# A change to a kernel

A Trainium2 kernel in raw Bass. Each change is traced through the code before it is run; then its result is given, and at the end why.

## The inputs

From the reference program:

~~~python
D_MODEL = 1024
BATCH = 1
SEQ = 256
DEPTH = 2
DEC_BATCH = 8
DEC_SEQ = 1
PAST_LEN = 1024
PAGE_SIZE = 128
N_EVEN = (DEPTH + 1) // 2
N_ODD = DEPTH // 2
MIX_WIDTH = D_MODEL
CONV_CH = MIX_WIDTH // 2
CONV_GROUPS = 8
CONV_W = 3
SGU_CH = MIX_WIDTH // 2
SGU_GROUPS = 4
SGU_GROUP_CH = SGU_CH // SGU_GROUPS
CHUNK = 128
N_HEADS = 16
HEAD_DIM = MIX_WIDTH // N_HEADS
N_KV_HEADS = 4
GROUP = N_HEADS // N_KV_HEADS
ROPE_DIM = HEAD_DIM // 4
ROPE_THETA = 500000.0
IDX_HEADS = 8
IDX_DIM = 64
IDX_ROPE_DIM = IDX_DIM // 4
TOPK_MAX = 256
Q_BLOCK = 64
D_FF = 256 * ((8 * D_MODEL // 3 + 255) // 256)
N_EXPERTS = 8
TOP_K = 2
D_EXPERT = D_MODEL
ALPHA = (2 * DEPTH) ** 0.25
BETA = (8 * DEPTH) ** -0.25
LN_EPS = 1e-5
EVEN_IN = 3 * CONV_CH + 2 * SGU_CH
EVEN_SPLITS = [CONV_CH, 2 * CONV_CH, 3 * CONV_CH, 3 * CONV_CH + SGU_CH]
Q_END = N_HEADS * HEAD_DIM
K_END = Q_END + N_KV_HEADS * HEAD_DIM
V_END = K_END + N_KV_HEADS * HEAD_DIM
QI_END = V_END + IDX_HEADS * IDX_DIM
~~~

The reference program's inputs, by name, type and shape:

~~~text
x_prompt: float32 [1, 256, 1024]
x_sample: float32 [8, 1, 1024]
cache_k: float32 [1, 80, 128, 4, 64]
cache_v: float32 [1, 80, 128, 4, 64]
cache_kidx: float32 [1, 80, 128, 64]
state_conv: float32 [1, 8, 2, 512]
page_table: int32 [8, 8]
ln1_g: float32 [2, 1024]
ln1_b: float32 [2, 1024]
ln2_g: float32 [2, 1024]
ln2_b: float32 [2, 1024]
w_in_even: float32 [1, 1024, 2560]
conv_w: float32 [1, 3, 512]
sgu_ln_g: float32 [1, 512]
sgu_ln_b: float32 [1, 512]
sgu_w: float32 [1, 4, 128, 128]
sgu_b: float32 [1, 4, 128]
w_out_even: float32 [1, 1024, 1024]
ffn_w1: float32 [1, 1024, 2816]
ffn_w3: float32 [1, 1024, 2816]
ffn_w2: float32 [1, 2816, 1024]
w_in_odd: float32 [1, 1024, 2120]
w_out_odd: float32 [1, 1024, 1024]
router_w: float32 [1, 1024, 8]
router_b: float32 [1, 8]
moe_w1: float32 [1, 8, 1024, 1024]
moe_w3: float32 [1, 8, 1024, 1024]
moe_w2: float32 [1, 8, 1024, 1024]
~~~

## The kernel

This version passes the check below. Parts that the changes do not touch are left out, as marked.

~~~python
from contextlib import ExitStack
import numpy as np
import concourse.bass as bass
from concourse import mybir
F32 = mybir.dt.float32
I32 = mybir.dt.int32
U32 = mybir.dt.uint32
ALU = mybir.AluOpType
ACT = mybir.ActivationFunctionType
AX = mybir.AxisListType.X
P = 128
D = 1024
KD = D // P
TP, TS = 256, 8
T = TP + TS
# ... lines 16 to 18 left out
NE = 8
CAP = 96
WIDE = 128
ROUNDS = -(-(TP + TS) // CAP)
MAXP = NE + 6
PAST, PAGE = 1024, 128
NPOOL = 80
NPG = PAST // PAGE
# ... lines 27 to 37 left out
class Count:
    def __init__(self, sem):
        self.sem, self.base, self.k, self.phase = sem, 0, 0, 0
    def inc(self, ins, by=1):
        ins.then_inc(self.sem, by)
        self.k += by
        return self.base + self.k
    def enter(self, i, per):
        self.start, self.per = self.base + self.k, per
        self.base, self.k, self.phase = self.start + i * per, 0, self.start
    def leave(self, n):
        assert self.k == self.per, (self.k, self.per)
        self.base, self.k = 0, self.start + n * self.per
        self.phase = 0
# ... lines 52 to 58 stand in the diff
        ctx.enter_context(nc.allow_non_contiguous_dma(reason="small tables and packed vectors"))
        def sb(name, shape, dt=F32):
            return ctx.enter_context(nc.sbuf_tensor(name, shape, dt))
        def sem(name):
            return ctx.enter_context(nc.semaphore(name))
        slot = [sb(f"slot{i}", [P, 4096]) for i in range(NSLOT)]
        xw = sb("xw", [P, KD, T + 2])
        rw = sb("rw", [P, KD, T + 2])
        xT, rT = xw[:, :, 0:T], rw[:, :, 0:T]
        sqT = sb("sqT", [P, KD, T])
        hT = sb("hT", [P, KF, T])
        yT = sb("yT", [P, KD, T])
        scr = sb("scr", [P, 6144])
# ... lines 72 to 81 left out
        silu = sb("silu", [P, 2, T])
        eps = sb("eps", [P, 1])
        w00 = sb("w00", [P, 2, 4])
        idx = sb("idx", [P, 1, NPG], I32)
        idxf = sb("idxf", [P, NPG])
# ... lines 87 to 94 left out
        digit = sb("digit", [P, 8], I32)
        key = sb("key", [P, 4], I32)
# ... lines 97 to 99 left out
        mxi = sb("mxi", [P, 3, 8], U32)
# ... lines 101 to 110 left out
        rowk = sb("rowk", [P, 3, 2], I32)
# ... lines 112 to 115 left out
        npass = sb("npass", [1, 1], I32)
# ... lines 117 to 119 left out
        iotac = sb("iotac", [P, CAP])
        qlist = sb("qlist", [1, 16], I32)
# ... lines 122 to 127 left out
        before = square[:, 3, :]
        all1 = square[:, 4, :]
        ps = [ctx.enter_context(nc.psum_tensor(f"ps{i}", [P, 512], F32)) for i in range(8)]
        zext = scr[:, 0:4 * 258].rearrange("p (c t) -> p c t", c=4)
        vtok = scr[:, 1040:2064].rearrange("p (t c) -> p t c", t=2)
        wsT = scr[:, 3072:3584].rearrange("p (g i) -> p g i", g=4)
        stT = scr[:, 4096:4160].rearrange("p (c n) -> p c n", c=4)
        str_ = scr[0:16, 4160:4672]
        zlast = scr[:, 4672:4712].rearrange("p (c n) -> p c n", c=4)
        zrow = scr[0:10, 4736:5248]
        vrow = scr[0:8, 5248:5760]
        cst = scr[:, 5760:5760 + 256]
        css = scr[:, 6016:6024]
        rel = [scr[:, 512 * i:512 * i + 512].rearrange("p (h s) -> p h s", h=2) for i in range(2)]
        sc = scr[:, 1024:1536].rearrange("p (t s) -> p t s", t=2)
        work = scr[:, 1536:2048].rearrange("p (t s) -> p t s", t=2)
        S = [a.rearrange("p (u h s) -> p u h s", u=2, h=2)
             for a in (scr[:, 2048:3072], scr[:, 3072:4096], hT[:, 0:4, :].rearrange("p c t -> p (c t)")[:, 0:1024])]
        PT = [scr[:, a:a + 1024] for a in (4096, 5120, 0)]
        kiraw = scr[:, 0:4096].rearrange("p (b x) -> p b x", b=TS)
        kiT = slot[0][:, :].rearrange("p (b x) -> p b x", b=TS)
        kiw = cache[:, 0:KD * 136].rearrange("p (k n) -> p k n", k=KD)
        X = cache[:, 0:1032]
        qw = cache[:, 1088:1856].rearrange("p (j b w) -> p j b w", j=2, b=TS)
        relB = scr[:, 2048:3088]
        wm = scr[:, 3088:3600].rearrange("p (s m) -> p s m", s=4)
        wrow = scr[0:8, 3600:3728]
# ... lines 155 to 166 left out
        places = [flat2(rw)[:, 0:2048], slot[2][:, 0:2048], flat2(sqT)[:, 0:2048], slot[2][:, 2048:4096],
                  slot[0][:, 0:2048], slot[3][:, 0:2048], slot[0][:, 2048:4096], slot[3][:, 2048:4096]]
        KT = [a.rearrange("p (g j x) -> p g j x", g=NPG, j=2) for a in places]
        stage = [cache[:, :], flat2(yT)[:, 0:2048]]
        vraw = places
        flat = lambda a: a[:].rearrange("p c t -> p (c t)")
        xrow = flat(hT)[:, 0:3072].rearrange("p (t d) -> p t d", t=3)
        xgT = flat(hT)[:, 3072:4096]
        hTs = flat(hT)[:, 4096:5120].rearrange("p (t h q) -> p t h q", t=4, h=2)
        hmid = flat(yT)[:, 1024:2048].rearrange("p (t n) -> p t n", t=4)
# ... lines 177 to 182 stand in the diff
                                          for a in (442, 448, 454, 464, 472))
        lfin = spare[:, 500:516]
        sgate = spare[0:8, 520:584].rearrange("p (k s) -> p k s", k=2)
        lgb = spare[:, 584:1096].rearrange("p (a n) -> p a n", a=2)
        shareT = spare[:, 1100:1100 + 288]
        ys = spare[:, 1400:1656]
        hTl = flat(hT)[:, 4096:4096 + 8 * 64].rearrange("p (h j s) -> p h j s", h=2, j=4)
        olast = flat(yT)[:, 0:CH]
        orow = flat(yT)[:, 0:1024].rearrange("p (t n) -> p t n", t=4)
        sel = scr[:, 0:3 * CAP].rearrange("p (t s) -> p t s", t=3)
        over_f, over_p = scr[:, 800:816], scr[:, 816:832]
        far1, far2 = scr[:, 960:968], scr[:, 968:976]
        keyed, rank, basew, slack = (scr[:, 976 + 8 * a:984 + 8 * a] for a in range(4))
        over96 = scr[:, 1008:1009]
        of_rank = scr[:, 1664:1728].rearrange("p (e r) -> p e r", e=NE)
        looked = scr[:, 1728:1856].rearrange("p (a e r) -> p a e r", a=2, e=NE)
        larger = scr[:, 1088:1152].rearrange("p (a e) -> p a e", a=NE)
        at_pass = scr[0:1, 1152:1176]
        listed = scr[0:1, 1216:1232]
        match = scr[0:1, 1232:1616].rearrange("p (i q) -> p i q", i=16)
        beyond = scr[:, 1040:1064].rearrange("p (t e) -> p t e", t=3)
        seventh = scr[:, 2048:6144]
# ... lines 205 to 207 left out
        lsb = silu[:, 0, :]
        gbc = [flat(sqT)[:, D * a:D * a + D] for a in range(2)]
        res = scr[:, :].rearrange("p (t k d) -> p t k d", t=3, k=2)
        silug = silu[:].rearrange("p a t -> p (a t)")[:, 0:512].rearrange("p (a n) -> p a n", a=2)
# ... lines 212 to 251 left out
        route_in, route_done, gate_e = sem("route_in"), sem("route_done"), sem("gate_e")
        xt_t, xt_copied, rows_stored = sem("xt_t"), sem("xt_copied"), sem("rows_stored")
        passes_stored = sem("passes_stored")
        wr_ready, wr_t, wr_copied = sem("wr_ready"), sem("wr_t"), sem("wr_copied")
        part_read, tvar_done, tstd_done, tscale_done = sem("part_read"), sem("tvar_done"), sem("tstd_done"), sem("tscale_done")
        l_done, l_copied, xhat_done = sem("l_done"), sem("l_copied"), sem("xhat_done")
        chosen, counted, passes_ready = sem("chosen"), sem("counted"), sem("passes_ready")
        sel_ready, sel_done, sel_copied = sem("sel_ready"), sem("sel_done"), sem("sel_copied")
        xg_in, rowk_ready, gb_in = sem("xg_in"), sem("rowk_ready"), sem("gb_in")
        list_ready, xq_t, xq_copied = sem("list_ready"), sem("xq_t"), sem("xq_copied")
        k_used, m_used, w13_done, w2_done = sem("k_used"), sem("m_used"), sem("w13_done"), sem("w2_done")
# ... lines 263 to 268 stand in the diff
            sem("even_stored"), sem("state_stored"), sem("kv_stored"), sem("y_stored"))
        dchain, tchain = sem("dchain"), sem("tchain")
        block = ctx.enter_context(nc.Block())
        S_EIN, S_EOUT, S_UP, S_UPLAST = (0, 1, 2, 3, 4), (5, 0), (1, 2, 3, 4, 5), 0
        S_DOWN, S_OIN, S_OOUT = (1, 2, 3, 4), (5, None, 1, 2, 3), (4, 5)
        EIN_ORDER = (4, 1, 2, 3, 0)
        TURN = (4, 5, 7)
        G_EIN = 0
        MIX_ORDER = ((0, 0), (1, 0), (0, 1), (1, 1), (1, 2), (0, 2), (1, 3), (0, 3))
        G_MIX = G_EIN + 16
# ... lines 279 to 285 left out
        def tiles_at(i):
            return (0, 3, 6, 8, 12, 14, 16)[i] if isinstance(i, int) else 3 * i - 2
        def rows_at(i):
            return CAP * i if isinstance(i, int) and i < 4 else CAP * i + WIDE - CAP
        def home(s, i):
            return (s - (min(i, 3) if isinstance(i, int) else 3)) % (NSLOT + 1)
# ... lines 292 to 300 left out
        def _(sp):
# ... lines 302 to 331 left out
            with sp.Fori(0, 2) as i:
                for n, s in enumerate(S_UP):
                    sp.wait_ge(group_done, before[n] + i * (G_UP + 4 * (n + 1) - before[n]))
                    a, b = up_views(s)
                    load(s, a, w1[:, :, bass.ds(i * 1280 + n * 256, 256)])
                    load(s, b, w3[:, :, bass.ds(i * 1280 + n * 256, 256)])
# ... lines 338 to 345 left out
            with sp.Fori(0, 2) as i:
                for n, s in enumerate(S_DOWN):
                    sp.wait_ge(group_done, before[n] + i * (G_DOWN + 2 * (n // 2 + 1) - before[n]))
                    load(s, slab(s, 11, 256), w2[:, n % 2, :, bass.ds(i * 512 + (n // 2) * 256, 256)])
            for n, s in enumerate(S_DOWN):
                last[s] = G_DOWN + 4 + 2 * (n // 2 + 1)
            sp.wait_ge(ki_stored, 16 * NPG * 4)
            sp.wait_ge(group_done, G_DOWN)
            sp.dma_start(slot[0][:, :], ki_pages.rearrange("p b g t -> p (b g t)")).then_inc(kit_in, 16)
            for i in range(2):
                sp.wait_ge(page_stored[i], 16 * NPG * TS // 2)
# ... lines 357 to 371 left out
            sp.dma_start(yT[:, 0:2, :].rearrange("p c t -> p (c t)")[:, 0:512], c_mask[:, 0:512]).then_inc(mask_in, 16)
            sp.dma_start(tri, c_mask[:, 512:768]).then_inc(mask_in, 16)
            sp.dma_start(tail[:, 0:682], c_tail[:, :]).then_inc(mask_in, 16)
            def load_keys(b):
                sp.dma_start(places[b], k_pages[b].rearrange("p g x -> p (g x)")).then_inc(k_in[b % 2], 16)
# ... lines 377 to 386 left out
            def load_expert(s, e, i):
                if s < 4:
                    for w, src in enumerate((moe_w1[0], moe_w3[0])):
                        rows = src[bass.ds(e, 1), 256 * s:256 * s + 256, :]
                        load(home(s, i), moe_slab(s, i)[:, :, w, :], rows.rearrange("e (k p) n -> p (e k) n", p=P))
                else:
                    rows = moe_w2[0][bass.ds(e, 1), CH * (s - 4):CH * (s - 4) + CH, :]
# ... lines 394 to 429 left out
            many = sp.value_load(npass[0:1, 0:1], min_val=1, max_val=MAXP - 7)
            sp.wait_ge(list_ready, 1)
            def next_expert(i):
                e = sp.value_load(qlist[0:1, i:i + 1] if isinstance(i, int) else qlist[0:1, bass.ds(i, 1)],
                                  min_val=0, max_val=2 * NE - 1) % NE
                for s in range(NSLOT):
                    if not isinstance(i, int) or i > 3:
# ... lines 437 to 456 left out
        def _(pool):
            pool.memset(ones[:], 1.0 / D).then_inc(pool_consts, 1)
            pool.memset(one8[:], 1.0).then_inc(pool_consts, 1)
            pool.iota(iota24[:], pattern=[[0, 3], [1, 8]], base=0, channel_multiplier=0,
                      allow_small_or_imprecise_dtypes=True).then_inc(pool_consts, 1)
            pool.iota(iotac[:], pattern=[[1, CAP]], base=1, channel_multiplier=0,
                      allow_small_or_imprecise_dtypes=True).then_inc(pool_consts, 1)
            pool.memset(eps[:], EPS).then_inc(pool_consts, 1)
            n = 0
            for dst, src in ((vec[:], vec_cols), (wsT, sgu_w), (stT, state_cols),
                             (flat(hT)[:, 0:512], sgu_b.rearrange("l g i -> l (g i)").to_broadcast([P, 512])),
                             (str_, state_conv[0].rearrange("b w c -> (b w) c")),
                             (w00[:, 0, :], sgu_w[0:1, :, 0].to_broadcast([P, 4])),
                             (w00[:, 1, :], sgu_b[0, :, 0:1].rearrange("g a -> a g").to_broadcast([P, 4]))):
# ... lines 471 to 474 left out
            pool.affine_select(out=wsT, in_=wsT, pattern=[[0, 4], [1, P]], compare_op=ALU.is_ge, fill=0.0,
                               base=0, channel_multiplier=-1).then_inc(causal_w, 1)
            pool.dma_start(conv_s[0, :, 0, :], str_[1:16:2, :]).then_inc(state_stored, 16)
            pool.wait_ge(slab_in[S_EIN[1]], 16)
            pool.dma_start(rope[:], c_rope.rearrange("a p t -> p a t")).then_inc(idx_in, 16)
            pool.dma_start(pick[:], c_pick[0:8, :]).then_inc(idx_in, 16)
            pool.dma_start(sg[:], c_pick[8:9, :].rearrange("a p -> p a")).then_inc(idx_in, 16)
            pool.dma_start(wrt[:], router_w[0].rearrange("(k p) e -> p k e", p=P)).then_inc(idx_in, 16)
            pool.dma_start(wrb[:], router_b).then_inc(idx_in, 16)
            pool.dma_start(comb[:], c_comb[:, 0:NE]).then_inc(idx_in, 16)
            pool.dma_start(by_rank[:], c_comb[:, NE + P:].rearrange("p (a r) -> p a r", a=3)).then_inc(idx_in, 16)
            for pg in range(NPG):
                src = page_table[:, pg:pg + 1].rearrange("b a -> a b").to_broadcast([16, TS])
                pool.dma_start(idx[16 * pg:16 * pg + 16, 0, :], src).then_inc(idx_in, 16)
            pool.dma_start(digit[:], c_digit[:, :]).then_inc(idx_in, 16)
# ... lines 490 to 493 left out
            off = lambda a, b: bass.IndirectOffsetOnAxis(ap=idx[:, a, b:b + 1].bitcast(U32), axis=0)
            def gather_page(b):
                pool.indirect_dma_start(out=stage[b % 2], out_offset=None, in_=krows,
                                        in_offset=off(0, b)).then_inc(page_in[b % 2], 16)
            def gather_v(b):
                pool.indirect_dma_start(out=vraw[b], out_offset=None, in_=vrows,
                                        in_offset=off(0, b)).then_inc(v_in[b % 2], 16)
            def cosine(q, group):
# ... lines 502 to 509 left out
                pool.tensor_tensor(silu[:, q % 2, :], hT[:, n, :], rope[:, 1, :], ALU.mult).then_inc(cosd, 1)
            pool.wait_ge(group_free, G_EOUT)
            for b in range(TS):
                pool.indirect_dma_start(out=kiraw[:, b], out_offset=None, in_=kirows,
                                        in_offset=off(0, b)).then_inc(ki_in, 16)
            gather_page(0)
            pool.wait_ge(ki_in, 16 * TS)
            for half in range(2):
                for g in range(4):
                    row = 16 * (4 * half + g)
                    for r in range(4):
                        pool.dma_start(ki_pages[64 * half + r:64 * half + 64:4, :, g, :],
                                       kiraw[row:row + 16, :, PAGE * r:PAGE * r + PAGE]).then_inc(ki_stored, 16)
            pool.wait_ge(group_done, G_UP)
            for b in range(TS):
                if b + 1 < TS:
                    if b:
                        pool.wait_ge(page_stored[(b - 1) % 2], 16 * NPG * ((b - 1) // 2 + 1))
                    gather_page(b + 1)
                pool.wait_ge(page_in[b % 2], 16 * (b // 2 + 1))
                for g in range(NPG):
                    pool.dma_start(k_pages[b, :, g, :].rearrange("(q r) x -> q r x", r=8),
# ... lines 532 to 539 left out
            def scale_probs(u, half):
# ... lines 541 to 545 left out
                pool.tensor_tensor(row_, row_, stat[:, col:col + 3:2].unsqueeze(2).to_broadcast([P, 2, L]),
# ... lines 547 to 555 left out
            pool.wait_ge(qw_done, 1)
            for u in range(8):
                for half in range(2):
                    scale_probs(u, half)
                    if u < 4:
                        b = 4 * (u % 2) + 2 * half + u // 2
                        pool.wait_ge(k_mm, 4 * (u // 2) + 4)
                        gather_v(b)
            pool.wait_ge(so_done, 1)
            for a, v in enumerate((ln2_g, ln2_b)):
# ... lines 566 to 592 stand in the diff
                    pool.dma_start(rows[:, :, 256 * j:256 * j + 256],
                                   orow[32 * j:32 * j + 32, 0:nt]).then_inc(rows_stored, 16)
            one_pass(0, 3, THIN)
            one_pass(1, 3, WIDE)
            one_pass(2, 2, THIN)
            one_pass(3, 4, THIN)
            one_pass(4, 2)
            one_pass(5, 2)
            pool.wait_ge(passes_ready, 1)
            many = pool.value_load(npass[0:1, 0:1], min_val=1, max_val=MAXP - 7)
            with pool.Fori(6, many + 6) as i:
                one_pass(i, 3)
            pool.wait_ge(rows_stored, 96 + 64 * (many + 6))
            pool.wait_ge(w13_done, tiles_at(many + 6) + 1)
            pool.sem_inc(passes_stored, 1)
            for t in range(3):
                m = P if t < 2 else 8
                for k in range(2):
                    pool.indirect_dma_start(out=res[0:m, t, k, :], out_offset=None, in_=r_rows,
                                            in_offset=bass.IndirectOffsetOnAxis(
                                                ap=rowk[0:m, t, k:k + 1].bitcast(U32), axis=0)).then_inc(res_in[t], 16)
        @block.tensor
        def _(pe):
# ... lines 616 to 618 left out
            def arrived(s, by=16):
                loads[s].k += by
                pe.wait_ge(slab_in[s], loads[s].base + loads[s].k)
            def bank():
                g = done.base + done.k
# ... lines 624 to 658 left out
            def totals():
# ... lines 660 to 662 left out
                pe.matmul(ps[4][:, 0:T], strip[:, 0:1].to_broadcast([P, P]), var[:], start=True, stop=True)
                pe.matmul(ps[5][:, 0:T], strip[:, 1:2].to_broadcast([P, P]), var[:], start=True,
# ... lines 665 to 776 left out
            def rotate(n, g):
# ... lines 778 to 781 left out
                pe.matmul(ps[4][:, 0:T], rot, silu[:, q % 2, :], start=True, stop=True).then_inc(rot_done, 1)
# ... lines 783 to 1023 left out
            pe.wait_ge(xhat_done, 3)
            for u in range(3):
                for t in range(3):
                    m = P if t < 2 else 8
                    for j in range(4):
                        mm = pe.matmul(ps[(3, 3, 7)[u]][32 * j:32 * j + 32, 256 * (u % 2):256 * (u % 2) + 256],
                                       sel[0:m, t, 32 * u:32 * u + 32], xrow[0:m, t, 256 * j:256 * j + 256],
# ... lines 1031 to 1041 left out
            many = pe.value_load(npass[0:1, 0:1], min_val=1, max_val=MAXP - 7)
            def rows_t(cap):
                for a in range(2):
                    for c in range(4):
                        mm = pe.transpose(ps[a][:, cap * c:cap * c + cap], xg[0:cap, P * (4 * a + c):P * (4 * a + c) + P],
                                          square[0:cap, 0, 0:cap])
                    mm.then_inc(xq_t, 1)
            def gate_up(i, nt, cap=None):
                base, cap = tiles_at(i), cap or 32 * nt
                first = isinstance(i, int) and i == 0
                pe.wait_ge(xq_copied, 1 if first else 2 * i + 2)
                for k in range(KD):
# ... lines 1054 to 1057 left out
                    for t in range(nt):
# ... lines 1059 to 1067 left out
            def turn_hidden(i, nt, t):
                base = tiles_at(i)
                turned = (3, 7, 3) if nt < 4 else (2, 3, 2, 3)
                pe.wait_ge(h_done, base + (t + 1 if nt < 4 else max(t + 1, 3 + t % 2)))
                if t >= 2:
                    pe.wait_ge(h_copied, base + t - 1)
# ... lines 1074 to 1076 left out
            def one_pass(i, nt, after):
                base = tiles_at(i)
                def down(t, m):
                    if m % 4 == 0:
                        pe.wait_ge(h_copied, base + t + 1)
                    for j in range(4):
                        mm = pe.matmul(ps[4 + t][32 * j:32 * j + 32, 0:256],
                                       hTs[:, t, m % 2, 32 * (m // 2):32 * (m // 2) + 32],
                                       moe_slab(4 + m // 4, i)[:, m % 4, 256 * j:256 * j + 256], start=(m == 0), stop=(m == KD - 1))
                    return mm
                gate_up(i, nt)
                if not isinstance(i, int) or i:
                    pe.wait_ge(o_free, tiles_at(i))
                turn_hidden(i, nt, 0)
                turn_hidden(i, nt, 1)
                pe.wait_ge(xg_in, 16 * (i + 1))
                rows_t(after)
                arrived(home(4, i))
                for t in range(nt):
                    for m in range(4):
                        mm = down(t, m)
                    if t + 2 < nt:
                        turn_hidden(i, nt, t + 2)
                mm.then_inc(m_used, 1)
                arrived(home(5, i))
                for t in range(nt):
                    for m in range(4, KD):
                        mm = down(t, m)
                    mm.then_inc(w2_done, 1)
            def last_pass(i):
                gate_up(i, 2, CAP)
# ... lines 1108 to 1122 left out
                def own_sum(t):
                    for half in range(2):
                        pe.matmul(bank_of(t, half), ident, xrow[:, t, 512 * half:512 * half + 512], start=True, stop=False)
# ... lines 1126 to 1149 left out
                for n, (lhs, rows) in enumerate(((square[0:8, 0, 0:32], xrow[0:8, 2, :]), (sgate[:, 0, :], res[0:8, 2, 0, :]),
# ... lines 1151 to 1166 left out
            one_pass(0, 3, CAP)
            one_pass(1, 3, THIN)
            one_pass(2, 2, WIDE)
            one_pass(3, 4, THIN)
            one_pass(4, 2, THIN)
            one_pass(5, 2, CAP)
            with pe.Fori(6, many + 6) as i:
                for s in range(NSLOT):
                    loads[home(s, i)].enter(i - 6, 32 if s < 4 else 16)
                one_pass(i, 3, CAP)
# ... lines 1177 to 1180 left out
        def _(act):
            act.wait_ge(first_in, 16)
            act.dma_start(square[:], c_square.rearrange("a p q -> p a q")).then_inc(consts_in, 16)
# ... lines 1184 to 1207 left out
            def silus(m):
                if m < 2:
                    act.wait_ge(fold_done, 2 * m + 1)
                    act.activation(silu[:, m, :], silu[:, m, :], ACT.Silu,
                                   bias=fc[:, 4 * m + 1:4 * m + 2]).then_inc(silu_done, 1)
                    return
                act.wait_ge(group_done, G_UP + 2 * m + 1)
                if m < 4:
                    act.wait_ge(hid_done, m - 1)
                else:
                    act.wait_ge(group_free, G_UP + 2 * m - 2)
                act.activation(silu[:, m % 2, :], ps[(G_UP + 2 * m) % NB][:, 0:T], ACT.Silu).then_inc(silu_done, 1)
            vT = hT[:, 16:20, :]
            squares(4, vT, (group_free, G_EIN))
            act.wait_ge(even_in, 16 * 7)
            act.wait_ge(pool_consts, 5)
            norm(4, vT, vT, V_SG, V_SB)
            act.wait_ge(zeros_ready, 1)
            act.dma_start(r_rows.rearrange("(p a) (c q) -> p (a c) q", p=96, q=512),
# ... lines 1227 to 1232 stand in the diff
                silus(m)
            open_norm(xT, rw, G_DOWN, V_LN2G, V_LN2B)
            def bias_qi(i):
                act.wait_ge(fold_done, 4 + i + 1)
                act.activation(hT[:, QI + i, :], hT[:, QI + i, :], ACT.Identity,
                               bias=fc[:, 2 * i + 1:2 * i + 2]).then_inc(biased, 1)
            norm(KD, xT, xT, V_LN2G, V_LN2B)
            for i in range(4):
                bias_qi(i)
# ... lines 1242 to 1309 left out
            act.activation(gate[:, 3, :], eps[:, 0:1].to_broadcast([P, 3]), ACT.Exp)
# ... lines 1311 to 1334 left out
            act.activation(tstd, eps[:, 0:1].to_broadcast([P, 3]), ACT.Sqrt)
            for c in range(KD):
# ... lines 1337 to 1340 left out
                act.copy(xrow[:, 0:2, P * c:P * c + P],
                         ps[TURN[c % 3]][:, 0:2 * P].rearrange("p (t d) -> p t d", t=2))
                act.copy(xrow[0:8, 2, P * c:P * c + P], ps[TURN[c % 3]][0:8, 2 * P:3 * P]).then_inc(xt_copied, 1)
            act.wait_ge(tvar_done, 3)
            act.activation(tstd, mv[:, :, 1], ACT.Sqrt, bias=eps[:, 0:1]).then_inc(tstd_done, 1)
            act.wait_ge(tscale_done, 1)
            act.wait_ge(xt_copied, KD)
            for t in range(3):
                m = P if t < 2 else 8
                act.activation(xrow[0:m, t, :], xrow[0:m, t, :], ACT.Identity, scale=tscale[0:m, t:t + 1],
                               bias=nbias[0:m, t:t + 1]).then_inc(xhat_done, 1)
            for a in range(2):
                act.wait_ge(sel_done, a + 1)
                act.copy(hmid[:, 2 * a:(2, 3)[a], :].rearrange("p u n -> p (u n)"),
                         ps[(3, 7)[a]][:, 0:(512, 256)[a]]).then_inc(sel_copied, 1)
# ... lines 1356 to 1362 stand in the diff
                for t in range(nt):
                    act.wait_ge(w13_done, base + t + 1)
                    if t >= 2:
                        act.wait_ge(h_done, base + t - 1)
                    act.activation(silug[:, t % 2, :], ps[t][:, 0:256], ACT.Silu).then_inc(gated, 1)
            def one_pass(i, nt):
                base = tiles_at(i)
                turned = (3, 7, 3) if nt < 4 else (2, 3, 2, 3)
                silus_of(i, nt)
                for t in range(nt):
                    act.wait_ge(h_t, base + t + 1)
                    act.copy(hTs[:, t].rearrange("p h q -> p (h q)"), ps[turned[t]][:, 0:256]).then_inc(h_copied, 1)
            one_pass(0, 3)
            one_pass(1, 3)
            one_pass(2, 2)
            one_pass(3, 4)
            one_pass(4, 2)
            one_pass(5, 2)
            with act.Fori(6, many + 6) as i:
                one_pass(i, 3)
            silus_of(many + 6, 2)
            act.activation(tstd, eps[:, 0:1].to_broadcast([P, 3]), ACT.Sqrt)
            base = tiles_at(many + 6)
            for t in range(2):
                act.wait_ge(h_t, base + t + 1)
# ... lines 1388 to 1391 left out
            act.wait_ge(rows_stored, 96 + 64 * (many + 6))
            for half in range(2):
                act.wait_ge(w2_done, base + half + 1)
# ... lines 1395 to 1402 left out
        def _(dve):
# ... lines 1404 to 1411 left out
            def filled(ahead=0):
                dve.wait_ge(group_done, free.base + free.k + 1 + ahead)
# ... lines 1414 to 1468 left out
            V.memset(silu[:], 0.0).then_inc(zeros_ready, 1)
# ... lines 1470 to 1486 left out
            link(V.tensor_scalar(idxf[:], idxf[:], float(PAGE // RUN), sg[:, 0:1], ALU.mult, ALU.add))
            V.tensor_copy(idx[:, 0, :], idxf[:]).then_inc(idx_done, 1)
            per_k = lambda v: vec[:, v:v + KD].unsqueeze(2).to_broadcast([P, KD, NE])
            mark(V.tensor_tensor(wrx[:, :, 0:NE], wrt[:], per_k(V_LN1G + 8), ALU.mult))
            link(V.tensor_tensor(wrt[:], wrt[:], per_k(V_LN1B + 8), ALU.mult))
            V.tensor_reduce(out=wsum[:, 0, :], in_=wrx[:, :, 0:NE].rearrange("p k e -> p e k"), axis=AX, op=ALU.add)
            V.tensor_reduce(out=wsum[:, 1, :], in_=wrt[:].rearrange("p k e -> p e k"), axis=AX, op=ALU.add
# ... lines 1494 to 1519 left out
            for mix, g in MIX_ORDER:
# ... lines 1521 to 1523 left out
                else:
                    mark(V.tensor_scalar(css, hT[:, 16 + g, TP:T], w00[:, 0, g:g + 1], w00[:, 1, g:g + 1],
                                         ALU.mult, ALU.add))
                    link(V.tensor_tensor(cst.rearrange("p (t i) -> p t i", t=2),
                                         b[:, 0:TP].rearrange("p (t i) -> p t i", t=2),
                                         sgb[:, g:g + 1, :].to_broadcast([P, 2, P]), ALU.add))
                    V.tensor_tensor(yT[:, 4 + g, 0:TP], cst, hT[:, 12 + g, 0:TP], ALU.mult)
                    free.inc(V.tensor_tensor(yT[:, 4 + g, TP:T], css, hT[:, 12 + g, TP:T], ALU.mult))
                    dve.wait_ge(group_free, free.k)
            dve.wait_ge(z_t, 1)
            V.tensor_copy(zrow, ps[6][0:10, :]).then_inc(z_copied, 1)
# ... lines 1535 to 1541 stand in the diff
                V.scalar_tensor_tensor(out=hT[:, m, :], in0=hT[:, m, :], scalar=fc[:, 4 * m + 3:4 * m + 4],
                                       in1=silu[:, m, :], op0=ALU.add, op1=ALU.mult).then_inc(hid_done, 1)
            def up_step(c):
                if c == 3:
                    fold(1, hT[:, 0, :])
                if c == 5:
                    fold(2, silu[:, 1, :])
                if c == 6:
                    open_hidden(0)
                if c == 7:
                    fold(3, hT[:, 1, :])
                    open_hidden(1)
            open_norm(rT, silu[:, 0, :], up_step)
            def hidden(m, dst):
                filled(1)
                b = ps[(free.phase + free.k + 1) % NB]
                free.inc(V.tensor_tensor(dst, silu[:, m % 2, :], b[:, 0:T], ALU.mult), 2)
            silus = Count(silu_done)
            silus.k += 2
            for m in range(2, 20):
                silus.k += 1
                dve.wait_ge(silu_done, silus.base + silus.k)
                hidden(m, hT[:, m, :])
            for m in range(2):
                silus.k += 1
                dve.wait_ge(silu_done, silus.base + silus.k)
# ... lines 1568 to 1583 left out
            dve.wait_ge(page_stored[0], 16 * NPG * TS // 2)
# ... lines 1585 to 1588 left out
            V.tensor_copy(wrow.rearrange("h (b q) -> h b q", b=8),
                          wiT[:, TP:T].unsqueeze(2).to_broadcast([8, 8, 16])).then_inc(wrow_done, 1)
# ... lines 1591 to 1602 left out
            V.tensor_tensor(wm, ps[7][:, 64:192].unsqueeze(1).to_broadcast([P, 4, P]), maskw,
# ... lines 1604 to 1668 left out
            def masked_logits(u):
# ... lines 1670 to 1673 left out
                for half in range(2):
# ... lines 1675 to 1678 left out
                    link(V.scalar_tensor_tensor(
                        out=dst, in0=work[:, t:t + 1, 0:L].to_broadcast([P, 2, L]), scalar=NEG,
                        in1=src[:, :].rearrange("p (c s) -> p c s", c=2)[:, :, 0:L],
                        op0=ALU.mult, op1=ALU.add))
                    V.tensor_reduce(out=stat[:, col:col + 3:2], in_=dst, axis=AX, op=ALU.max,
# ... lines 1684 to 1700 left out
            for u in range(8):
# ... lines 1702 to 1714 left out
                if u == 1:
# ... lines 1716 to 1721 left out
                    V.tensor_reduce(out=sst[:, 2:3], in_=SS, axis=AX, op=ALU.max, negate=True).then_inc(smax_done, 1)
# ... lines 1723 to 1737 left out
            def part(c):
                dve.wait_ge(xt_copied, c + 1)
                for t in range(3):
                    m = P if t < 2 else 8
                    ins = V.bn_stats(bnp[0:m, t, 6 * c:6 * c + 6], xrow[0:m, t, P * c:P * c + P])
# ... lines 1743 to 1778 left out
            wide = lambda a: a.unsqueeze(2).to_broadcast([P, 3, 8])
            io = iota8.unsqueeze(1).to_broadcast([P, 3, 8])
# ... lines 1781 to 1789 left out
            V.tensor_tensor(sel, iotac[:].unsqueeze(1).to_broadcast([P, 3, CAP]),
                            place[:, :, 0:1].to_broadcast([P, 3, CAP]), ALU.is_equal).then_inc(sel_ready, 1)
            by_tile = lambda a: a.unsqueeze(1).to_broadcast([P, 3, NE])
# ... lines 1793 to 1795 left out
            link(V.tensor_tensor(larger, keyed.unsqueeze(1).to_broadcast([P, NE, NE]),
                                 keyed.unsqueeze(2).to_broadcast([P, NE, NE]), ALU.is_gt))
            link(V.tensor_reduce(out=rank, in_=larger, axis=AX, op=ALU.add))
            link(V.tensor_tensor(of_rank, iota8.unsqueeze(1).to_broadcast([P, NE, NE]),
                                 rank.unsqueeze(2).to_broadcast([P, NE, NE]), ALU.is_equal))
            for a, dst in enumerate((slack, basew)):
                mark(V.tensor_tensor(looked[:, a], of_rank, by_rank[:, a:a + 1, :].to_broadcast([P, NE, NE]), ALU.mult))
            dve.wait_ge(dchain, chain.k)
            for a, dst in enumerate((slack, basew)):
                mark(V.tensor_reduce(out=dst, in_=looked[:, a], axis=AX, op=ALU.add))
# ... lines 1806 to 1808 left out
            mark(V.tensor_scalar(over_f[:, 0:8], keyed, float(CAP), None, ALU.is_gt))
            link(V.tensor_scalar(over_f[:, 8:16], keyed, 2.0 * CAP, None, ALU.is_gt))
            link(V.tensor_tensor_scan(over_p, over_f, over_f, 0.0, ALU.add, ALU.bypass))
            V.tensor_scalar(npass[:], over_p[0:1, 15:16], 1.0, None, ALU.add).then_inc(passes_ready, 1)
            link(V.tensor_scalar(over96, over_p[:, 15:16], float(CAP), None, ALU.mult))
# ... lines 1814 to 1817 left out
            link(V.scalar_tensor_tensor(out=far1, in0=over_p[:, 0:8], scalar=float(CAP), in1=far2,
                                        op0=ALU.mult, op1=ALU.subtract))
            link(V.tensor_tensor(far2, over_p[:, 8:16], over_p[:, 0:8], ALU.subtract))
            mark(V.tensor_scalar(far1, far1, 6.0 * CAP + (WIDE - CAP) - CAP - 1.0, None, ALU.add))
            link(V.tensor_scalar(far2, far2, float(CAP), float(-CAP), ALU.mult, ALU.add))
            for far, first in ((far1, CAP + 1.0), (far2, 2.0 * CAP + 1.0)):
# ... lines 1824 to 1826 left out
            for k in range(2):
                link(V.tensor_tensor(tmp8b[:], tmp8[:], choice[:, k], ALU.mult))
                link(V.tensor_reduce(out=rowf[:, k, :], in_=tmp8b[:], axis=AX, op=ALU.add))
                ins = V.tensor_copy(rowk[:, :, k], rowf[:, k, :])
            ins.then_inc(rowk_ready, 1)
            def rows_by_channel(banks, base, cap):
                for a in range(2):
                    dve.wait_ge(xq_t, base + a + 1)
# ... lines 1835 to 1839 left out
            link(V.tensor_tensor(looked[0:1, 0], of_rank[0:1], by_rank[0:1, 2:3, :].to_broadcast([1, NE, NE]), ALU.mult))
            link(V.tensor_reduce(out=at_pass[:, 0:8], in_=looked[0:1, 0], axis=AX, op=ALU.add))
# ... lines 1842 to 1845 left out
            link(V.tensor_tensor(match, at_pass.unsqueeze(1).to_broadcast([1, 16, 24]),
                                 iotac[0:1, 0:16].unsqueeze(2).to_broadcast([1, 16, 24]), ALU.is_equal))
            link(V.tensor_tensor(match, match, iota24[0:1, :].unsqueeze(1).to_broadcast([1, 16, 24]), ALU.mult))
            link(V.tensor_reduce(out=listed, in_=match, axis=AX, op=ALU.add))
            V.tensor_copy(qlist[:], listed).then_inc(list_ready, 1)
            dve.wait_ge(xq_t, 2)
            for c in range(KD):
                ins = V.tensor_scalar(xgT[:, CAP * c:CAP * c + CAP].rearrange("p (u s) -> p u s", u=3),
                                      ps[4 + c % 2][:, 0:3 * P].rearrange("p (u j s) -> p j u s", u=3, j=4)[:, c // 2],
                                      vec[:, V_LN1G + 8 + c:V_LN1G + 9 + c], vec[:, V_LN1B + 8 + c:V_LN1B + 9 + c],
                                      ALU.mult, ALU.add)
                if c % 4 == 3:
                    ins.then_inc(xq_copied, 1)
            dve.wait_ge(gate_e, 1)
# ... lines 1860 to 1866 stand in the diff
                    m = P if t < 2 else 8
                    mine, wide_ = xrow[0:m, t, :], gbc[a][0:m]
                    mark(V.scalar_tensor_tensor(out=mine, in0=(mine, wide_)[a], scalar=ALPHA, in1=(wide_, mine)[a],
                                                op0=op0, op1=op1))
                dve.wait_ge(dchain, chain.k)
            def one_pass(i, nt, after):
                base = tiles_at(i)
                for t in range(nt):
                    dve.wait_ge(gated, base + t + 1)
                    V.tensor_tensor(hmid[:, t, :], silug[:, t % 2, :], ps[t][:, 256:512], ALU.mult).then_inc(h_done, 1)
                rows_by_channel((0, 1), 2 * i + 2, after)
                dve.wait_ge(rows_stored, 96 + 64 * i)
                for t in range(nt):
                    dve.wait_ge(w2_done, base + t + 1)
                    V.tensor_copy(orow[:, t, :], ps[4 + t][:, 0:256]).then_inc(o_free, 1)
            one_pass(0, 3, CAP)
            one_pass(1, 3, THIN)
            link(V.tensor_scalar(lbase, over_p[:, 15:16], float(CAP), float(CAP * (NE - 1) + WIDE - CAP), ALU.mult, ALU.add))
# ... lines 1885 to 1894 left out
            for t in range(3):
                V.tensor_scalar(share[:, t], iotac[:, 0:64].unsqueeze(1).to_broadcast([P, 2, 64]),
                                lslot[:, t:t + 1], lsum[:, t:t + 1],
                                ALU.is_equal, ALU.mult).then_inc(sel_ready, 1)
            one_pass(2, 2, WIDE)
            one_pass(3, 4, THIN)
            one_pass(4, 2, THIN)
            one_pass(5, 2, CAP)
            dve.wait_ge(passes_ready, 1)
            many = dve.value_load(npass[0:1, 0:1], min_val=1, max_val=MAXP - 7)
            with dve.Fori(6, many + 6) as i:
                one_pass(i, 3, CAP)
            tail = Count(tchain)
            then = lambda ins: dve.wait_ge(tchain, tail.inc(ins))
            def own(t):
                a, b = res[:, t, 0, :], res[:, t, 1, :]
                dve.wait_ge(res_in[t], 32)
                then(V.scalar_tensor_tensor(out=a, in0=a, scalar=ggate[:, 0, t:t + 1], in1=xrow[:, t, :],
                                            op0=ALU.mult, op1=ALU.add))
                V.scalar_tensor_tensor(out=xrow[:, t, :], in0=b, scalar=ggate[:, 1, t:t + 1], in1=a,
# ... lines 1915 to 1926 left out
            def scale(t):
# ... lines 1928 to 1930 left out
                V.scalar_tensor_tensor(out=a, in0=a, scalar=fin[:, t, 15:16], in1=cache[:, D:2 * D],
                                       op0=ALU.mult, op1=ALU.add).then_inc(final_ready, 1)
            base = tiles_at(many + 6)
            for t in range(2):
                dve.wait_ge(gated, base + t + 1)
# ... lines 1936 to 1958 left out
def constants():
# ... lines 1960 to 1965 left out
    square[2] = np.roll(np.eye(P), 64, axis=0)
# ... lines 1967 to 1969 left out
    pos = np.concatenate([np.arange(TP), np.full(TS, PAST)]).astype(np.float32)
# ... lines 1971 to 1981 left out
    pick[8] = row % (PAGE // RUN)
# ... lines 1983 to 2005 left out
    comb[:, 2 * NE + P:3 * NE + P] = CAP * passes + 32 * (passes >= 4) - 1
# ... lines 2007 to 2009 left out
    return {"c_square": square, "c_rope": rope, "c_pick": pick, "c_mask": mask, "c_tail": tail,
            "c_digit": np.ascontiguousarray(digit),
            "c_comb": comb}
INPUTS = ["x_cols", "cache_k", "cache_v", "cache_kidx", "state_conv", "state_cols", "vec_cols", "page_table",
          "ln1_g", "ln1_b", "ln2_g", "ln2_b", "w_in_even", "conv_w", "sgu_ln_g", "sgu_ln_b", "sgu_w", "sgu_b",
          "w_out_even", "ffn_w1", "ffn_w3", "ffn_w2", "w_in_odd", "w_out_odd", "router_w", "router_b",
          "moe_w1", "moe_w3", "moe_w2"]
OUTPUTS = [(1, TP, D), (TS, 1, D), (1, 1, TP, 4, 64), (1, 1, TP, 4, 64), (1, 1, TP, 64), (1, 1, 2, CH),
           (1, TS, 1, 4, 64), (1, TS, 1, 4, 64), (1, TS, 1, 64), (1, TS, 2, CH), (1, TS, 1, CH)]
def kernel(**inputs):
# ... lines 2020 to 2025 left out
    given["state_cols"] = given["state_conv"][0].reshape(2 * TS, 4, P).transpose(2, 1, 0)
    given["vec_cols"] = np.concatenate([given[name].reshape(-1, P) for name in (
        "ln1_g", "ln1_b", "ln2_g", "ln2_b", "sgu_ln_g", "sgu_ln_b", "conv_w")], 0).T
    given["sgu_w"] = given["sgu_w"][0].transpose(2, 0, 1)
    arrays = {name: np.ascontiguousarray(given[name]) for name in INPUTS}
    pages = arrays["cache_k"].reshape(NPOOL, PAGE, 2, 2, 64).transpose(0, 3, 4, 2, 1)
    arrays["cache_k"] = np.ascontiguousarray(pages).reshape(NPOOL, P, 2, PAGE)
    arrays["cache_kidx"] = np.ascontiguousarray(arrays["cache_kidx"][0].transpose(0, 2, 1))
    arrays.update(constants())
# ... lines 2035 to 2041 stand in the diff
    build(nc, *args)
    got = run_bass_kernel_spmd(nc, [arrays], core_ids=[0])
    return tuple(got.results[0][f"out_{i}"] for i in range(len(OUTPUTS)))
~~~

## The check

Each version is built for the chip and then run in the instruction-level simulator with its race detector on. The run must end, and the outputs must be finite and agree with the reference within bounds. A version can fail by a data race, a semaphore race, a deadlock, NaN or inf, wrong values, a read of memory that it has not written, or a refusal by the build. The simulator fills memory that was never written with NaN and refuses most reads of bytes that still belong to an earlier tile.

## Change 1, to the kernel above

~~~diff
--- before.py
+++ after.py
@@ -52,7 +52,7 @@
 def build(nc, x_cols, cache_k, cache_v, cache_kidx, state_conv, state_cols, vec_cols, page_table,
           ln1_g, ln1_b, ln2_g, ln2_b, w_in_even, conv_w, sgu_ln_g, sgu_ln_b, sgu_w, sgu_b,
           w_out_even, ffn_w1, ffn_w3, ffn_w2, w_in_odd, w_out_odd, router_w, router_b,
-          moe_w1, moe_w3, moe_w2, c_square, c_rope, c_pick, c_mask, c_tail, c_digit, c_comb, r_rows, k_pages, ki_pages,
+          moe_w1, moe_w3, moe_w2, c_square, c_rope, c_pick, c_mask, c_tail, c_digit, c_comb, r_rows, x_rows, r_ids, k_pages, ki_pages,
           y_p, y_s, k_p, v_p, ki_p, conv_p, k_s, v_s, ki_s, conv_s, chunk_s):
     ctx = ExitStack()
     with ctx:
@@ -177,6 +177,8 @@
         xg = flat(rw)[:, 0:D]
         spare = flat(xw)
         fold4 = spare[:, 0:P]
+        listed_ids = spare[:, 128:144]
+        ids = scr[:, 1856:1904].bitcast(I32).rearrange("p (t c) -> p t c", t=3)
         share = spare[:, 1664:2048].rearrange("p (t h s) -> p t h s", t=3, h=2)
         lbase, lslot, lsum = spare[:, 440:441], spare[:, 460:463], spare[:, 482:485]
         lrel, lin, lrank, lgate, ggate = (spare[:, a:a + 6].rearrange("p (k t) -> p k t", k=2)
@@ -263,6 +265,7 @@
         gated, h_done, h_t, h_copied, o_free = sem("gated"), sem("h_done"), sem("h_t"), sem("h_copied"), sem("o_free")
         res_in = [sem(f"res_in{t}") for t in range(3)]
         zeros_ready, rows_cleared = sem("zeros_ready"), sem("rows_cleared")
+        x_stored, ids_ready, ids_in, ids_read = sem("x_stored"), sem("ids_ready"), sem("ids_in"), sem("ids_read")
         own_ready, sum_done, lpart, lfold = sem("own_ready"), sem("sum_done"), sem("lpart"), sem("lfold")
         fvar, fstd, final_ready = sem("fvar"), sem("fstd"), sem("final_ready")
         even_stored, state_stored, kv_stored, y_stored = (
@@ -566,27 +569,44 @@
                 pool.dma_start(cache[:, D * a:D * a + D], v[1:2, :].to_broadcast([P, D])).then_inc(gb_in, 16)
             for a, v in enumerate((ln1_g, ln1_b)):
                 pool.dma_start(gbc[a], v[1:2, :].to_broadcast([P, D])).then_inc(gb_in, 16)
-            pool.wait_ge(rows_cleared, 16)
+            pool.iota(ids, pattern=[[P, 3], [0, 16]], base=0, channel_multiplier=1,
+                      allow_small_or_imprecise_dtypes=True).then_inc(ids_ready, 1)
+            pool.wait_ge(ids_ready, 1)
+            for t in range(3):
+                m = P if t < 2 else 8
+                pool.wait_ge(xhat_done, t + 1)
+                pool.dma_start(x_rows[P * t:P * t + m, :], xrow[0:m, t, :]).then_inc(x_stored, 16)
+            pool.wait_ge(rows_cleared, 32)
             pool.wait_ge(rowk_ready, 1)
             for t in range(3):
                 m = P if t < 2 else 8
-                pool.wait_ge(xhat_done, t + 1)
                 for k in range(2):
-                    pool.indirect_dma_start(out=r_rows, out_offset=bass.IndirectOffsetOnAxis(
+                    pool.indirect_dma_start(out=r_ids, out_offset=bass.IndirectOffsetOnAxis(
                                                 ap=rowk[0:m, t, k:k + 1].bitcast(U32), axis=0),
-                                            in_=xrow[0:m, t, :], in_offset=None).then_inc(rows_stored, 16)
+                                            in_=ids[0:m, t, :].bitcast(F32), in_offset=None).then_inc(rows_stored, 16)
+            def fetch(n):
+                pool.indirect_dma_start(out=xg[0:n], out_offset=None, in_=x_rows,
+                                        in_offset=bass.IndirectOffsetOnAxis(ap=listed_ids[0:n, 0:1].bitcast(U32), axis=0)
+                                        ).then_inc(xg_in, 16)
             pool.wait_ge(rows_stored, 96)
-            pool.dma_start(xg[0:CAP], r_rows[CAP:2 * CAP, :]).then_inc(xg_in, 16)
+            pool.dma_start(listed_ids[0:CAP], r_ids[CAP:2 * CAP, :]).then_inc(ids_in, 16)
+            pool.wait_ge(x_stored, 48)
+            pool.wait_ge(ids_in, 16)
+            fetch(CAP)
             pool.dma_start(fold4, c_comb[:, NE:NE + P]).then_inc(gb_in, 16)
             for a, v in enumerate((ln2_g, ln2_b)):
                 for j in range(4):
                     pool.dma_start(lgb[32 * j:32 * j + 32, a, :],
                                    v[1:2, 256 * j:256 * j + 256].to_broadcast([32, 256])).then_inc(gb_in, 16)
-            def rows_of(i, n):
-                return r_rows[rows_at(i):rows_at(i) + n, :] if isinstance(i, int) else r_rows[bass.ds(rows_at(i), n), :]
-            def one_pass(i, nt, fetch=CAP):
+            def rows_of(i, n, of=r_rows):
+                return of[rows_at(i):rows_at(i) + n, :] if isinstance(i, int) else of[bass.ds(rows_at(i), n), :]
+            def one_pass(i, nt, n=CAP):
+                pool.wait_ge(xg_in, 16 * (i + 1))
+                pool.dma_start(listed_ids[0:n], rows_of(i + 2, n, r_ids)).then_inc(ids_in, 16)
+                pool.wait_ge(ids_in, 16 * (i + 2))
                 pool.wait_ge(xq_t, 2 * i + 4)
-                pool.dma_start(xg[0:fetch], rows_of(i + 2, fetch)).then_inc(xg_in, 16)
+                pool.sem_inc(ids_read, 1)
+                fetch(n)
                 pool.wait_ge(o_free, tiles_at(i + 1))
                 rows = rows_of(i, 32 * nt).rearrange("(t p) n -> p t n", p=32)
                 for j in range(4):
@@ -1227,6 +1247,8 @@
                           silu[0:96].rearrange("p a t -> p (a t)")[:, 0:512].unsqueeze(1)
                           .to_broadcast([96, 2 * (MAXP + 3), 512])
                           ).then_inc(rows_cleared, 16)
+            act.dma_start(r_ids.rearrange("(p a) c -> p (a c)", p=96),
+                          silu[0:96].rearrange("p a t -> p (a t)")[:, 0:16 * (MAXP + 3)]).then_inc(rows_cleared, 16)
             open_norm(rT, xw, G_EOUT, V_LN1G, V_LN1B)
             norm(KD, rT, rT, V_LN1G, V_LN1B, between=lambda c: silus(c // 4) if c in (3, 7) else None)
             for m in range(2, KF):
@@ -1356,7 +1378,7 @@
             act.wait_ge(route_in, 1)
             act.activation(gate[:, 1, :], gate[:, 0, :], ACT.Exp).then_inc(gate_e, 1)
             act.wait_ge(passes_ready, 1)
-            act.wait_ge(rows_cleared, 16)
+            act.wait_ge(rows_cleared, 32)
             many = act.value_load(npass[0:1, 0:1], min_val=1, max_val=MAXP - 7)
             def silus_of(i, nt):
                 base = tiles_at(i)
@@ -1535,7 +1557,7 @@
             dve.wait_ge(z_t, 2)
             V.tensor_copy(vrow, ps[7][0:8, :]).then_inc(z_copied, 1)
             residual(KD, rT, xT)
-            dve.wait_ge(rows_cleared, 16)
+            dve.wait_ge(rows_cleared, 32)
             def open_hidden(m):
                 dve.wait_ge(silu_done, m + 1)
                 dve.wait_ge(fold_done, folds[0])
@@ -1860,7 +1882,7 @@
             link(V.tensor_scalar(gate[:, 2, :], gate[:, 1, :], 1.0, None, ALU.add))
             link(V.reciprocal(gate[:, 2, :], gate[:, 2, :]))
             mark(V.tensor_tensor(gate[:, 3, :], gate[:, 2, :], gate[:, 1, :], ALU.mult))
-            dve.wait_ge(rows_stored, 96)
+            dve.wait_ge(x_stored, 48)
             dve.wait_ge(gb_in, 64)
             for a, (op0, op1) in enumerate(((ALU.mult, ALU.mult), (ALU.mult, ALU.add))):
                 for t in range(3):
@@ -2035,7 +2057,8 @@
     args = [nc.dram_tensor(name, a.shape, mybir.dt.from_np(a.dtype), kind="ExternalInput").ap()
             for name, a in arrays.items()]
     scratch = [nc.dram_tensor(name, shape, F32, kind="Internal").ap()
-               for name, shape in (("r_rows", ((MAXP + 3) * CAP, D)), ("k_pages", (TS, P, NPG, 2 * PAGE)),
+               for name, shape in (("r_rows", ((MAXP + 3) * CAP, D)), ("x_rows", (T, D)), ("r_ids", ((MAXP + 3) * CAP, 16)),
+                                   ("k_pages", (TS, P, NPG, 2 * PAGE)),
                                    ("ki_pages", (P, TS, NPG // 2, PAGE)))]
     args += scratch
     args += [nc.dram_tensor(f"out_{i}", shape, F32, kind="ExternalOutput").ap() for i, shape in enumerate(OUTPUTS)]
~~~

### Trace

1. The hunks, in order.
- `build` gains DRAM arguments `x_rows, r_ids`.
- New views: `listed_ids = spare[:, 128:144]`, and `ids = scr[:, 1856:1904]` as int32 [P, 3, 16].
- Four semaphores: `x_stored`, `ids_ready`, `ids_in`, `ids_read`.
- Pool: an iota into `ids`, three stores of `xrow` to `x_rows`, six scatters into `r_ids` instead of `r_rows`, then each `xg` fill becomes an id load plus an indirect gather.
- ScalarE queue: a second clearing DMA, into `r_ids`. Waits on `rows_cleared` go from 16 to 32 on Pool, ScalarE and VectorE.
- VectorE: `rows_stored, 96` becomes `x_stored, 48` before `xrow` is scaled.
- Host: the scratch list gains two tensors.

2. Argument order. Scratch is `r_rows, x_rows, r_ids, k_pages, ki_pages`; the signature has the same five after `c_comb`. They match.

3. Clearing shapes. MAXP = 8 + 6 = 14, so `r_ids` is 17·96 = 1632 rows of 16. `"(p a) c -> p (a c)", p=96` gives [96, 272]. The source is `[:, 0:16 * 17]`, 272 of 528 columns of `silu`, all zeroed before `zeros_ready`. Every word of `r_ids` is therefore written, and padding ids are 0, a legal row.

4. Can `silu` be overwritten while the second clear reads it? VectorE's `dve.wait_ge(rows_cleared, 32)` stands before `open_norm(rT, silu[:, 0, :], up_step)`. ScalarE's `silus(0)` waits `fold_done`; the body of `fold` is left out, but the `fold` calls shown are in `up_step`, behind that wait. Two DMAs of 16 each make exactly 32, so neither can be missing when the wait passes.

5. The iota. Pattern `[[P, 3], [0, 16]]` with channel multiplier 1 writes 128t + p to all 16 words, matching row 128t + p of `x_rows`. It is an SBUF write by Pool, which is permitted. `pool.wait_ge(ids_ready, 1)` precedes the DMAs that read it.

6. Is `scr[1856:1904]` free? `looked` ends at 1856 and `seventh` begins at 2048. `work` (1536:2048) covers it during attention. Pool's iota comes after its own `scale_probs(7, ...)` calls, which consume logits made from `work`, and after `pool.wait_ge(so_done, 1)`. `res` covers it later, but Pool fills `res` after `rows_stored` has passed 96 and much more. Some views, lines 205 to 207 among them, are left out. No printed view collides.

7. `x_rows` coverage and order. Stores cover rows 0–127, 128–255, 256–263: all T = 264. Each follows `xhat_done, t + 1`. VectorE then changes `xrow` in place; does a store still read it? `dve.wait_ge(x_stored, 48)` needs all three full counts, and a full count means the data landed, as the Trainium skill's DMA page states under why a DMA increments by 16. The scatters no longer read `xrow`, so dropping 96 there is sound. The selection matmuls' reads of `xrow` are covered by the earlier `dve.wait_ge(xq_t, 2)`.

8. Did the dropped 96 protect anything else on VectorE? The next writes are `xrow`, then `hmid`; before `orow` stands `dve.wait_ge(rows_stored, 96 + 64 * i)`. `lbase` is in `spare` but comes after two passes. Nothing printed loses its order. `gb_in, 64` counts four loads (two cache, two `gbc`); `fold4` also increments it, and is now issued later on Pool than before. Could its increments help meet 64? That possibility is no wider than in the passing code, where `fold4` was issued right after the first `xg` load; here an id load, two completion waits and a gather stand between.

9. Scatter legality. Source `ids[0:m, t, :].bitcast(F32)` is [m, 16], and the destination row is 16 float32. Dtypes agree, so no cast happens and the integer bits survive. Target rows come from `rowk`, as before, one slot per choice. `pool.wait_ge(rows_cleared, 32)` orders the clear first; `rows_stored, 96` = 6·16 orders the first id read.

10. First fetch. `listed_ids[0:96]` loads rows 96–191; `x_stored, 48` and `ids_in, 16` are awaited, then `fetch(CAP)` brings `xg_in` to 16. `listed_ids` overlays `xw` columns 128–143. By `xhat_done`, all rT turns have been copied (`act.wait_ge(xt_copied, KD)`), and `fold4`, adjacent in the same old tensor, was overwritten after the same 96. It ends at 128, and the other printed `spare` views begin at 440 or above.

11. Pass 0 on Pool: wait `xg_in` 16 (the first gather has finished with `listed_ids`), load 64-or-so ids of pass 2 (THIN's value is left out), wait `ids_in` 32, wait `xq_t` 4, fetch, so `xg_in` becomes 32. PE in pass 0 waits `xg_in` 16, transposes `xg`, and takes `xq_t` from 2 to 4. No cycle: PE needs only the already issued gather.

12. Pass 1: `xg_in` 32, ids of pass 3, rows 288–415 (WIDE = 128), `ids_in` 48, `xq_t` 6, `xg_in` 48. PE pass 1 waits 32, pass 2 waits 48 and transposes WIDE. Counts agree. Pass 5 reads `rows_at(7)` = 704.

13. Loop. At i = 6, waits are `xg_in` 112 and `ids_in` 128; seven gathers and then eight id loads exist. At most many = 7, i = 12: the id rows start at 14·96 + 32 = 1376 and end at 1472, below 1632. All waits use absolute expressions in i, like the existing ones. The final gather writes an `xg` that no later pass reads, as the final copy did.

14. Can `xg_in` or `ids_in` be met by wrong increments? Each has one DMA outstanding: the next id load is issued after its gather's full count, and the next gather after `ids_in`. PE's wait 16(i+1) precedes the transposes that release the next gather through `xq_t`. `ids_read` is incremented by `pool.sem_inc` and no printed line waits on it; idle, with no wait to race.

15. Contents of `r_rows`. Previously it held inputs and outputs; now only zeros, then outputs. Stores follow `rows_cleared, 32`. The final `res` gathers wait for all `rows_stored`. From pass 1 on, padding slots now compute token 0 rather than zeros, finite, and chosen slots in `rowk` never point at padding. `x_rows` is never rewritten, so late gathers still see unscaled rows.

16. Weighing. Every new count, shape and lifetime checked closes. The riskiest new access is the reload of `listed_ids` beside a gather reading its offsets; `pool.wait_ge(xg_in, 16 * (i + 1))` closes it. Residual risk lies in left-out views over `scr[1856:1904]` or `spare[128:144]`. The forecast is a pass.

Verdict before the run: it passes the check (chance of passing: 82 in 100).

### Result

The version passed the check. It also gave the right result on a Trainium2 chip.

## Why change 1 passed

A near version produced NaN or inf:

~~~text
NonfiniteError: r_rows has 11264 nan elements, 8.59375% of the runs that the gather moves
~~~

From that version to this one:

~~~diff
--- before.py
+++ after.py
@@ -265,5 +265,5 @@
         gated, h_done, h_t, h_copied, o_free = sem("gated"), sem("h_done"), sem("h_t"), sem("h_copied"), sem("o_free")
         res_in = [sem(f"res_in{t}") for t in range(3)]
-        zeros_ready, ids_cleared = sem("zeros_ready"), sem("ids_cleared")
+        zeros_ready, rows_cleared = sem("zeros_ready"), sem("rows_cleared")
         x_stored, ids_ready, ids_in, ids_read = sem("x_stored"), sem("ids_ready"), sem("ids_in"), sem("ids_read")
         own_ready, sum_done, lpart, lfold = sem("own_ready"), sem("sum_done"), sem("lpart"), sem("lfold")
@@ -577,5 +577,5 @@
                 pool.wait_ge(xhat_done, t + 1)
                 pool.dma_start(x_rows[P * t:P * t + m, :], xrow[0:m, t, :]).then_inc(x_stored, 16)
-            pool.wait_ge(ids_cleared, 16)
+            pool.wait_ge(rows_cleared, 32)
             pool.wait_ge(rowk_ready, 1)
             for t in range(3):
@@ -1244,6 +1244,10 @@
             norm(4, vT, vT, V_SG, V_SB)
             act.wait_ge(zeros_ready, 1)
+            act.dma_start(r_rows.rearrange("(p a) (c q) -> p (a c) q", p=96, q=512),
+                          silu[0:96].rearrange("p a t -> p (a t)")[:, 0:512].unsqueeze(1)
+                          .to_broadcast([96, 2 * (MAXP + 3), 512])
+                          ).then_inc(rows_cleared, 16)
             act.dma_start(r_ids.rearrange("(p a) c -> p (a c)", p=96),
-                          silu[0:96].rearrange("p a t -> p (a t)")[:, 0:16 * (MAXP + 3)]).then_inc(ids_cleared, 16)
+                          silu[0:96].rearrange("p a t -> p (a t)")[:, 0:16 * (MAXP + 3)]).then_inc(rows_cleared, 16)
             open_norm(rT, xw, G_EOUT, V_LN1G, V_LN1B)
             norm(KD, rT, rT, V_LN1G, V_LN1B, between=lambda c: silus(c // 4) if c in (3, 7) else None)
@@ -1375,4 +1379,5 @@
             act.activation(gate[:, 1, :], gate[:, 0, :], ACT.Exp).then_inc(gate_e, 1)
             act.wait_ge(passes_ready, 1)
+            act.wait_ge(rows_cleared, 32)
             many = act.value_load(npass[0:1, 0:1], min_val=1, max_val=MAXP - 7)
             def silus_of(i, nt):
@@ -1553,5 +1558,5 @@
             V.tensor_copy(vrow, ps[7][0:8, :]).then_inc(z_copied, 1)
             residual(KD, rT, xT)
-            dve.wait_ge(ids_cleared, 16)
+            dve.wait_ge(rows_cleared, 32)
             def open_hidden(m):
                 dve.wait_ge(silu_done, m + 1)
~~~

The easiest place to break is the last pass. Pool stores outputs for passes 0 to `many + 5` only, matching `96 + 64 * (many + 6)`. `last_pass` has no printed store to `r_rows`. The final gathers into `res` nevertheless take every `rowk` row. The old kernel scattered `xrow` to those rows; change 1 sends that scatter to `r_ids`, so the clear of `r_rows` is now what fills unstored rows.

That clear covers 96 · 34 · 512 = 1,671,168 words, exactly 1632 · 1024. `pool.wait_ge(rows_cleared, 32)` requires both clears to land before any output store or final gather.

The near version drops the `r_rows` clear and keeps only the `r_ids` one. Its message counts 11264 = 11 · 1024 NaN elements, and 11 of 128 rows is 8.59375%, which is one full-tile gather. These are likely tokens placed in the last pass, whose result is added by another route. The lines computing `ggate` are left out. A zero gate would not help, since zero times NaN is NaN. The deciding rule comes from the stated check and the message: every gathered row must have been written, even one whose value should not count.

The trace in hindsight. The forecast was right. Step 15 came closest: `r_rows` holds "only zeros, then outputs", and gathers follow the stores. It did not notice that last-pass rows are gathered without ever being stored, so the need for the clear was missed; step 3 sized only the `r_ids` clear. The pass settles the doubts in steps 6 and 10 about unseen views for this simulated run, and the separate chip run gave the right result. Step 4 leaned on the omitted body of `fold`, and step 11 on the omitted value of `THIN`.

To carry over. When a scatter that filled a DRAM scratch buffer is redirected, list every row later gathered against every row still stored, and find the clear and wait that cover the difference.
